# A change to a kernel

A Trainium2 kernel in raw Bass. Each change is traced through the code before it is run; then its result is given, and at the end why.

## The inputs

From the reference program:

~~~python
D_MODEL = 1024
BATCH = 1
SEQ = 256
DEPTH = 2
GROUP_WIDTH = D_MODEL // 4
HEAD_DIM = 64
N_HEADS_GROUP = GROUP_WIDTH // HEAD_DIM
D_MIX = 4 * GROUP_WIDTH
MOBA_BLOCK = 256
MOBA_TOPK = 3
MOBA_Q_CHUNK = 32
MLA_Q_RANK = 192
MLA_KV_RANK = 128
MLA_NOPE = 64
MLA_ROPE = 32
MLA_V = HEAD_DIM
MLA_QK = MLA_NOPE + MLA_ROPE
SB_Q_BLOCK = 128
SSM_HEADDIM = 64
SSM_HEADS = GROUP_WIDTH // SSM_HEADDIM
SSM_GROUPS = 2
SSM_STATE = 64
SSM_CONV = 4
SSM_CHUNK = 128
SSM_XBC = GROUP_WIDTH + 2 * SSM_GROUPS * SSM_STATE
D_FF = 2816
FFN_CONV = 3
ROPE_THETA = 10000.0
ATTN_Q_BLOCK = 128
EPS = 1e-6
MOBA_COLS = 3 * GROUP_WIDTH
MLA_COLS = MLA_Q_RANK + MLA_KV_RANK + MLA_ROPE
SB_COLS = 3 * GROUP_WIDTH
SSM_COLS = GROUP_WIDTH + SSM_XBC + SSM_HEADS
IN_COLS = MOBA_COLS + MLA_COLS + SB_COLS + SSM_COLS
CHUNK = 64
N_META = 16
META_PAD = CHUNK - N_META
A_HEADS = 8
IDX_HEADS = 8
IDX_DIM = 64
DSA_MAX_K = 256
A_QBLK = 64
B_HEADS = 8
B_VDIM = 2 * HEAD_DIM
C_HEADS = 8
C_KV_HEADS = 2
def setup_inputs(seed=0):
    out = dict(first_inputs(seed))
    for name, value in second_inputs(seed + 1).items():
        if name != "x":
            out[name + "_2"] = value
    return out
def setup_inputs(seed=0):
    import zlib
    import numpy as np
    out = dict(_drawn_inputs(seed))
    spreads = {}
    factors = {'ssm_conv_b': 3.555,
     'ffn_conv_b': 2.813,
     'ffn1_norm_2': 3.292,
     'ffn2_norm_2': 3.893,
     'ev_a_q_norm_2': 8.0,
     'ev_a_k_norm_2': 8.0,
     'od_c_q_norm_2': 8.0,
     'od_c_k_norm_2': 8.0,
     'od_c_sinks_2': 8.0,
     'od_d_scale_2': 4.419}
    for name, (base, spread) in spreads.items():
        noise = np.random.default_rng([zlib.crc32(name.encode()), seed]).standard_normal(out[name].shape)
        drawn = base * np.exp(spread * noise) if base else spread * noise
        out[name] = __import__('jax').numpy.asarray(drawn.astype(out[name].dtype))
    for name, factor in factors.items():
        out[name] = (out[name] * factor).astype(out[name].dtype)
    return out
~~~

## The kernel

This version passes the check below. Parts that the changes do not touch are left out, as marked.

~~~python
from collections import namedtuple
from contextlib import ExitStack
import numpy as np
# ... lines 4 to 9 stand in the diff
AX = mybir.AxisListType
P = 128
D = 1024
KD = D // P
SEQ = 256
META = 16
TT = SEQ + META
# ... lines 17 to 26 stand in the diff
NEG = -1e30
# ... lines 28 to 30 left out
TILES2 = [(0, 80), (80, 128), (208, 64)]
# ... lines 32 to 41 stand in the diff
    sb_z sb_na sb_l sb_sp sb_tail sb_arg sb_e sb_a
    ssm_init ssm_conv ssm_xc ssm_na ssm_l ssm_dt ssm_tr ssm_cb ssm_arg ssm_e ssm_m ssm_y
    ix_logit ix_relu ix_acc ix_ready iw_ready picked_ready
# ... lines 45 to 64 stand in the diff
    ffn(2)
    mixer(MIX_EVEN)
    ffn(3)
    ffn(4)
# ... lines 69 to 77 stand in the diff
    for name, w in widths:
# ... lines 79 to 87 left out
CC = columns([("ident", 128), ("ones", 128), ("blk", 128), ("rot", 128), ("rot_mla", 128), ("later", 128),
# ... lines 89 to 136 left out
    for kt, (t0, tl) in enumerate(TILES2):
# ... lines 138 to 145 left out
    for qt, (t0, tl) in enumerate(TILES2):
# ... lines 147 to 150 left out
def build_program(nc, wmix, wfi, wfo, wmla, params, consts, masks, xin, positions, out):
    chunks = plan_chunks()
    mix_at = {}
    at = 0
    for source, width, _ in chunks:
# ... lines 156 to 158 left out
    with ExitStack() as ctx:
        def sb(name, shape, dt=F32):
# ... lines 161 to 189 stand in the diff
        CQ, CKV, KR = G[:, 4:6, :], G[:, 6, :], G[:, 7, :]
# ... lines 191 to 196 left out
        S = Signals(*[ctx.enter_context(nc.semaphore(n)) for n in SIGNALS.split()])
        def C(name, width, rows=P):
            return con[0:rows, CC[name]:CC[name] + width]
        def A(name, i=0, rows=P):
            return par[0:rows, PC[name] + i:PC[name] + i + 1]
        ident, ones, blk = C("ident", P), C("ones", P), C("blk", P)
# ... lines 203 to 209 stand in the diff
        def norm_plan(T, n, src, ms, dst, gains=None, rows=P, width=P, one=None, over_tiles=False, rot=None,
# ... lines 211 to 239 left out
        def soft_plan(T, tiles, heads, masks, scale, head0=0, sink=False, copy_to=None):
# ... lines 241 to 256 left out
        def counter():
            seen = {}
            def upto(s, n=1):
                seen[id(s)] = seen.get(id(s), 0) + n
                return seen[id(s)]
            return upto
        def chunk_counter():
            taken = [0]
            def take(n=1):
                taken[0] += n
                return taken[0] - n
            return take
        block = ctx.enter_context(nc.Block())
        @block.sync
        def _(sp):
            sp.dma_start(X[:, :, META:TT], xin[:, 0:KD * SEQ].rearrange("p (k t) -> p k t", k=KD)).then_inc(S.x_in, 16)
# ... lines 273 to 285 stand in the diff
                    source, width, _done = chunks[c]
# ... lines 287 to 322 stand in the diff
            load_ffn(3)
            sp.wait_ge(S.picked_ready, 3)
            sp.dma_start(mask[:].rearrange("p q t -> p (q t)"), masks[1]).then_inc(S.swa_in, 16)
# ... lines 326 to 347 stand in the diff
                    for k in range(kt):
                        mm = pe.matmul(PS[0:m, bank, 0:T], w[0:rows, k, c0:c0 + m], src[0:rows, k, 0:T],
                                       start=k == 0, stop=k == kt - 1)
                return mm
# ... lines 352 to 380 left out
            def softmax(a):
                for qt, (q0, ql) in enumerate(a.tiles):
# ... lines 383 to 394 left out
                    mm.then_inc(S.sm_pt, 1)
                pe.wait_ge(S.sm_ptc, upto(S.sm_ptc))
                values(a.T, a.tiles, a.head0)
                if a.copy_to is not None:
# ... lines 399 to 404 stand in the diff
                norm_rope(moba_qk(l))
                c = take()
                w = wat(landed(c), KD, 512)
                tokens(w, 0, 512, TILES1, [(4, 0), (5, 0)]).then_inc(S.prod_done, 1)
# ... lines 409 to 471 left out
                for kt in range(2):
                    for g in range(2):
                        lo = HD * g
                        at = 256 * kt
                        mm = pe.matmul(PS[:, 4 + g, at:at + SEQ - P * kt], QK[lo:lo + HD, 2, P * kt:P * kt + P],
                                       QK[lo:lo + HD, 3, P * kt:SEQ], start=True, stop=True)
                mm.then_inc(S.ssm_cb, 1)
# ... lines 479 to 490 stand in the diff
                    norm_rope(qk2("evq" if t0 == 0 else "evk", 4, t0))
                c = take()
                tokens(wat(landed(c), KD, 512), 0, 512, TILES2, [(4, 0), (5, 0), (6, 0)]).then_inc(S.prod_done, 1)
                c = take()
                tiles(wat(landed(c), KD, 512), [(P * i, P, i) for i in range(4)], TT).then_inc(S.prod_done, 1)
# ... lines 496 to 529 left out
                for g in range(2):
                    for kt, (t0, tl) in enumerate(TILES2):
# ... lines 532 to 537 left out
                        mm.then_inc(S.rt_s, 1)
                    pe.wait_ge(S.rt_m, upto(S.rt_m))
                    for j in range(4):
                        for kt, (t0, tl) in enumerate(TILES2):
                            mm = pe.matmul(PS[:, 4 + j, t0:TT], VP[0:tl, kt, 4 * g + j, :], PT[0:tl, kt, j, t0:TT],
# ... lines 543 to 554 stand in the diff
                c = take()
                w = wat(landed(c), KD, 384)
                tiles(w, [(0, P, 0), (P, P, 1)], TT)
                tokens(w, 256, P, TILES2, [(7, 0), (7, P), (7, 2 * P)]).then_inc(S.prod_done, 1)
# ... lines 559 to 568 left out
                for g in range(4):
# ... lines 570 to 610 stand in the diff
                ffn(SEQ)
# ... lines 612 to 616 left out
            ffn(TT)
# ... lines 618 to 635 stand in the diff
                src = q.src
                if isinstance(q.src, int):
                    act.wait_ge(S.nr_raw, upto(S.nr_raw))
                    src = W0[0:q.rows, 0:q.n, 0:q.T]
                act.activation(W1[0:q.rows, 0:q.n, 0:q.T], src, ACT.Square).then_inc(S.nr_sq, 1)
# ... lines 641 to 646 left out
            def softmax(a):
                for qt, (q0, ql) in enumerate(a.tiles):
# ... lines 649 to 658 left out
                    for kt in range(qt + 1):
                        t0, tl = a.tiles[kt]
                        cp = act.copy(PT[0:tl, kt, :, q0:q0 + ql],
# ... lines 662 to 668 stand in the diff
                softmax(moba_soft())
# ... lines 670 to 672 left out
                act.copy(rawdt[:, 0:SEQ], PS[0:4, 7, 0:SEQ]).then_inc(S.kr_ready, 1)
# ... lines 674 to 681 left out
                for kt in (1, 0):
                    R = SEQ - P * kt
# ... lines 684 to 702 left out
                act.activation(ea, A(f"alog{l}", 0, 4), ACT.Exp).then_inc(S.ssm_l, 1)
                for kt in range(2):
                    R = SEQ - P * kt
                    act.wait_ge(S.ssm_arg, upto(S.ssm_arg))
# ... lines 707 to 715 stand in the diff
                norm_rope(qk2("evk", 4, 4))
# ... lines 717 to 720 left out
                act.copy(IK, PS[:, 4, 0:TT]).then_inc(S.ix_ready, 1)
# ... lines 722 to 732 left out
                for g in range(2):
                    product(take())
# ... lines 735 to 743 stand in the diff
                norm_rope(qk2("odk", 2, 4))
                product(take())
# ... lines 746 to 761 stand in the diff
                        tap = par[:, bass.ds(i * 8 + (8 * r + at + 2), 1)]
                        bias = par[:, bass.ds(i * 8 + (8 * r + at + 3), 1)]
                        ins = act.activation(W1[:, 2 * (r % 2) + j, 0:T], PS[:, 2 * r + j, 0:T], ACT.Identity, bias=bias,
# ... lines 765 to 779 stand in the diff
            act.wait_ge(S.rope_ang, 1)
            for j in range(2):
                act.activation(rope[:, 2 * j + 1, :], W1[:, j, 0:SEQ], ACT.Sin)
# ... lines 783 to 812 stand in the diff
                if q.norm:
                    if isinstance(q.src, int):
                        dve.tensor_copy(w0, PS[0:q.rows, q.src:q.src + q.n, 0:q.T]).then_inc(S.nr_raw, 1)
# ... lines 816 to 873 left out
            def copy_heads(rows, kt, head0, n, src):
# ... lines 875 to 881 stand in the diff
                product(take())
# ... lines 883 to 903 left out
                for kt in (1, 0):
                    R = SEQ - P * kt
# ... lines 906 to 944 left out
                dve.tensor_tensor_scan(acum[:, 0:SEQ], C("ones", P, 4)[:, 0:1].to_broadcast([4, SEQ]), dts[:, 0:SEQ], 0.0,
                                       ALU.mult, ALU.add).then_inc(S.ssm_dt, 1)
# ... lines 947 to 951 left out
                for kt in range(2):
                    R = SEQ - P * kt
# ... lines 954 to 970 left out
                dve.tensor_tensor(out=W0[:, 0:2, 0:SEQ], in0=W0[:, 0:2, 0:SEQ], in1=ZS[:, :, 0:SEQ],
# ... lines 972 to 983 stand in the diff
                product(take())
# ... lines 985 to 1029 left out
                for g in range(2):
# ... lines 1031 to 1038 left out
                    dve.wait_ge(S.pv_done, upto(S.pv_done))
# ... lines 1040 to 1053 stand in the diff
                product(take())
                for kt, (t0, tl) in enumerate(TILES2):
                    for g in range(2):
                        src = PS[0:tl, 7, P * kt + HD * g:P * kt + HD * g + HD].unsqueeze(1).to_broadcast([tl, 2, HD])
# ... lines 1058 to 1079 left out
                product(take())
# ... lines 1081 to 1095 stand in the diff
                            for j in range(2):
                                tap = par[:, bass.ds(i * 8 + (8 * r + PC[conv] + 4 * j + 2 - s), 1)]
                                w = W1[:, 2 * (r % 2) + j, s:T]
# ... lines 1099 to 1134 stand in the diff
            c3 = float(np.float32(two_pi - c1 - c2))
            magic = float(1.5 * 2 ** 23)
            for j in range(2):
# ... lines 1138 to 1143 left out
                chain(dve.tensor_scalar(a, a, 3.1415925, -3.1415925, ALU.min, ALU.max))
# ... lines 1145 to 1161 stand in the diff
    out[:rows] = w.reshape(k, rows, w.shape[1]).transpose(1, 0, 2)
    return out.reshape(P, -1)
def layout_weights(i):
    mix = []
    def add(w, rows=P):
        mix.append(tile_rows(w, rows).ravel())
    for l in range(DEPTH):
# ... lines 1169 to 1173 left out
        add(np.concatenate([w[:, mla:mla + 320], pad, w[:, mla + 320:mla + 352], w[:, ssm + 768:ssm + 772]], 1))
# ... lines 1175 to 1182 stand in the diff
    add(np.concatenate([w[:, 2048:2112], w[:, 2048:2112], w[:, 2112:2120]], 1))
    for c0 in range(2120, 2120 + 3072, 512):
# ... lines 1185 to 1188 left out
    add(w[:, 0:512])
# ... lines 1190 to 1203 stand in the diff
        wmla.append(np.concatenate([
# ... lines 1205 to 1210 left out
    def put(name, a, at=0):
# ... lines 1212 to 1243 left out
    wmix, wfi, wfo, wmla = layout_weights(i)
# ... lines 1245 to 1259 left out
~~~

## The check

Each version is built for the chip and then run in the instruction-level simulator with its race detector on. The run must end, and the outputs must be finite and agree with the reference within bounds. A version can fail by a data race, a semaphore race, a deadlock, NaN or inf, wrong values, a read of memory that it has not written, or a refusal by the build. The simulator fills memory that was never written with NaN and refuses most reads of bytes that still belong to an earlier tile. The race detector takes semaphore waits and drains, with what follows from them, as order. Queue order serves between TensorE's matmuls and transposes, except in the row-tile case below; on another engine it does not order a compute instruction's write after an earlier compute instruction's read, whatever the distance. It also counts as data races, when nothing orders them, two engines on one PSUM bank and 32-partition quadrant, reads included; two matmuls from different row tiles of one tiling mode into one bank and quadrant; and two Pool instructions in which different Q7 cores both read or both write the same 16 partitions, the cores being counted from each operand's start partition. A wait on an engine's compute instruction covers its earlier compute instructions. Most reads of SBUF or PSUM bytes last written under another tensor's name are refused, padding included.

## Change 1, to the kernel above

~~~diff
--- before.py
+++ after.py
@@ -4,6 +4,7 @@
 import concourse.bass as bass
 from concourse import mybir
 F32 = mybir.dt.float32
+F32R = mybir.dt.float32r
 I32 = mybir.dt.int32
 ALU = mybir.AluOpType
 ACT = mybir.ActivationFunctionType
@@ -17,10 +18,8 @@
 DEPTH = 2
 FF = 2816
 KF = FF // P
-FCH = 256
-NFI = FF // FCH
-OCH = 256
-NFO = D // OCH
+NSPLIT = KF + KD
+WIN, WOUT = KD * 2 * P, KF * P
 HD = 64
 TOPK = min(256, SEQ // 4)
 EPS = 1e-6
@@ -32,10 +31,10 @@
 NormPlan = namedtuple("NormPlan", "T n src ms dst gains rows width one over_tiles rot norm post")
 SoftPlan = namedtuple("SoftPlan", "T tiles heads masks scale head0 sink copy_to")
 SIGNALS = '''
-    con_in par_in x_in pos_in mask_in swa_in wm_in0 wm_in1 out_written wa0 wa1 wb0 wb1
+    con_in par_in x_in pos_in mask_in swa_in wm_in0 wm_in1 out_written wa0 wa1 w_hi w_lo
     dve_chain act_chain rope_ang rope_ready
-    x_done squares sumsq rstd_ready h_ready
-    prod_done silu_done act_done conv_init conv_done out_done
+    x_tile sq_tile sq_sum sumsq rstd_ready hn_half hi_half h_ready
+    prod_done ffn_done silu_done act_done conv_init conv_done
     nr_raw nr_sq nr_ms nr_rs nr_n nr_rot nr_done
     v_ready v_zero sub_done kr_ready qk_ready pv_done pv_copied
     sm_qk sm_nb sm_exp sm_p sm_pt sm_ptc
@@ -45,20 +44,17 @@
     rt_s rt_m gate_ready dx_ready pool_y mix_ready'''
 Signals = namedtuple("Signals", SIGNALS)
 def plan_chunks():
-    out, done = [], 0
-    def add(source, width, steps):
-        nonlocal done
-        done += steps
-        out.append((source, width, done))
+    out, mix, split = [], 0, 0
     def ffn(f):
-        for j in range(NFI):
-            add(("ffn", f, j), KD * 2 * FCH, 2)
-    mix = 0
+        nonlocal split
+        for j in range(NSPLIT):
+            split += 1
+            out.append((("ffn", f, j), WIN if j < KF else WOUT, ("w_lo", split)))
     def mixer(widths):
         nonlocal mix
         for w in widths:
-            add(("mix", mix), w, 1)
             mix += 1
+            out.append((("mix", mix - 1), w, ("prod_done", mix)))
     for l in range(DEPTH):
         mixer(MIX1)
         ffn(l)
@@ -69,9 +65,9 @@
     mixer(MIX_ODD)
     ffn(5)
     return out
-MIX1 = [KD * 512, KD * 512, KD * 420, KD * 512, KD * 512, KD * 256, KD * 512, KD * 512]
+MIX1 = [KD * 512, KD * 512, KD * 420, KD * 512, KD * 512, KD * 256] + [KD * 256] * 4
 MIX_EVEN = [KD * 512] * 4 + [KD * 136] + [KD * 512] * 6 + [12 * 256] * 4
-MIX_ODD = [KD * 512, KD * 384, KD * 512, 4 * 128, KD * 512, KD * 512]
+MIX_ODD = [KD * 512, KD * 384, KD * 512, 4 * 128] + [KD * 256] * 4
 WM = 2 * 384 + 4 * 96 + 256
 def columns(widths):
     at, out = 0, {}
@@ -161,29 +157,34 @@
             return ctx.enter_context(nc.sbuf_tensor(name, shape, dt))
         PS = ctx.enter_context(nc.psum_tensor("PS", [P, 8, 512], F32))
         wa = sb("wa", [P, 2, KD * 512])
-        wb = sb("wb", [P, 2, KF * OCH])
-        wm = sb("wm", [P, WM])
+        whi = [sb(f"whi{i}", [P, WOUT], F32R) for i in range(2)]
+        wlo = [sb(f"wlo{i}", [P, WOUT], F32R) for i in range(2)]
         X = sb("X", [P, KD, TT])
-        H = sb("H", [P, KD, TT])
-        hidden = sb("hidden", [P, KF, TT])
         par = sb("par", [P, PC["end"]])
         con = sb("con", [P, CC["end"]])
         mask = sb("mask", [P, 3, TT])
+        rstd = sb("rstd", [P, TT])
+        sq = sb("sq", [P, 2, TT])
+        sqsum = sb("sqsum", [P, TT])
+        W0, W1, W2 = (sb(f"W{i}", [P, 4, TT]) for i in range(3))
+        rope = sb("rope", [P, 4, SEQ])
+        small = sb("small", [P, 64])
+        with ExitStack() as ffn_ctx:
+            def sbf(name, shape, dt=F32R):
+                return ffn_ctx.enter_context(nc.sbuf_tensor(name, shape, dt))
+            Hhi, Hlo = sbf("Hhi", [P, KD, TT]), sbf("Hlo", [P, KD, TT])
+            hidhi, hidlo = sbf("hidhi", [P, KF, TT]), sbf("hidlo", [P, KF, TT])
+        wm = sb("wm", [P, WM])
+        H = sb("H", [P, KD, TT])
         picked = sb("picked", [P, 3, TT])
-        rstd = sb("rstd", [P, TT])
-        W0, W1, W2 = (sb(f"W{i}", [P, 4, TT]) for i in range(3))
         QK = sb("QK", [P, 8, TT])
         VP = sb("VP", [P, 3, 8, P])
         MIX = sb("MIX", [P, 12, TT])
         G = sb("G", [P, 8, TT])
-        posi = sb("posi", [P, SEQ], I32)
-        rope = sb("rope", [P, 4, SEQ])
-        small = sb("small", [P, 64])
-        PT = hidden[:, 0:12, :].rearrange("p (k h) t -> p k h t", k=3)
-        PB = hidden[:, 12:16, :]
-        IQ = hidden[:, 16:20, :]
-        IK = hidden[:, 20, :]
-        dts = hidden[0:4, 21, :]
+        PT = sb("PT", [P, 3, 4, TT])
+        PB = sb("PB", [P, 4, TT])
+        IQ, IK, dts = PT[:, 0, :, :], PT[:, 1, 0, :], PT[0:4, 2, 3, :]
+        posi = PT[:, 0, 0, 0:SEQ].bitcast(I32)
         rawdt, dt_, acum = G[0:4, 0, :], G[0:4, 1, :], G[0:4, 2, :]
         ea = small[0:4, 0:1]
         ZS = G[:, 4:6, :]
@@ -203,7 +204,7 @@
         def wat(slot, n, w):
             return wa[:, slot, 0:n * w].rearrange("p (k c) -> p k c", k=n)
         WA = (S.wa0, S.wa1)
-        WB = (S.wb0, S.wb1)
+        FREES = {"prod_done": S.prod_done, "w_lo": S.w_lo}
         rope64 = (C("rot", P), rope[:, 0, :], rope[:, 1, :])
         rope_mla = (C("rot_mla", 96, 96), rope[0:96, 2, :], rope[0:96, 3, :])
         rope_ret = (C("rot", P), C("rcos", TT), C("rsin", TT))
@@ -273,13 +274,13 @@
             sp.dma_start(X[:, :, 0:META], xin[:, KD * SEQ:KD * TT].rearrange("p (k t) -> p k t", k=KD)).then_inc(S.x_in, 16)
             sp.dma_start(con[:], consts).then_inc(S.con_in, 16)
             sp.dma_start(par[:], params).then_inc(S.par_in, 16)
-            sp.dma_start(posi[:], positions.to_broadcast([P, SEQ])).then_inc(S.pos_in, 16)
+            sp.dma_start(posi, positions.to_broadcast([P, SEQ])).then_inc(S.pos_in, 16)
             sp.dma_start(mask[:].rearrange("p q t -> p (q t)"), masks[0]).then_inc(S.mask_in, 16)
             take = chunk_counter()
-            take_b = chunk_counter()
             def slot_free(c):
                 if c >= 2:
-                    sp.wait_ge(S.prod_done, chunks[c - 2][2])
+                    name, value = chunks[c - 2][2]
+                    sp.wait_ge(FREES[name], value)
             def load_mix(n):
                 for _ in range(n):
                     c = take()
@@ -287,36 +288,31 @@
                     slot_free(c)
                     src = wmix[mix_at[source[1]]:mix_at[source[1]] + P * width].rearrange("(p w) -> p w", p=P)
                     sp.dma_start(wa[:, c % 2, 0:width], src).then_inc(WA[c % 2], 16)
-            def load_out(f, q):
-                b = take_b()
-                if b >= 2:
-                    sp.wait_ge(S.out_done, 2 * (b - 1))
-                sp.dma_start(wb[:, b % 2, :], wfo[f * NFO + q]).then_inc(WB[b % 2], 16)
             def load_ffn(f):
-                load_out(f, 0)
-                load_out(f, 1)
-                c = take(NFI)
-                done = chunks[c][2] - 2
-                slot_free(c)
-                with sp.Fori(0, NFI // 2) as i:
-                    for s in range(2):
-                        sp.wait_ge(S.prod_done, 4 * i + (done - 2 + 2 * s))
-                        sp.dma_start(wa[:, (c + s) % 2, :], wfi[bass.ds(i * 2 + (f * NFI + s), 1)].rearrange(
-                            "o p w -> (o p) w")).then_inc(WA[(c + s) % 2], 16)
-                slot_free(c + NFI - 1)
-                sp.dma_start(wa[:, (c + NFI - 1) % 2, :], wfi[f * NFI + NFI - 1]).then_inc(WA[(c + NFI - 1) % 2], 16)
-                load_out(f, 2)
-                load_out(f, 3)
-            def load_mla(l, c_free):
+                c = take(NSPLIT)
+                for j in range(2):
+                    slot_free(c + j)
+                    sp.dma_start(wa[:, (c + j) % 2, 0:WIN], wfi[f * KF + j]).then_inc(WA[(c + j) % 2], 16)
+                with sp.Fori(0, (KF - 2) // 4) as i:
+                    for r in range(4):
+                        slot = (c + r) % 2
+                        sp.wait_ge(S.w_lo, 4 * i + (NSPLIT * f + r + 1))
+                        sp.dma_start(wa[:, slot, 0:WIN], wfi[bass.ds(i * 4 + (f * KF + 2 + r), 1)].rearrange(
+                            "o p w -> (o p) w")).then_inc(WA[slot], 16)
+                for m in range(KD):
+                    slot_free(c + KF + m)
+                    sp.dma_start(wa[:, (c + m) % 2, 0:WOUT], wfo[f * KD + m]).then_inc(WA[(c + m) % 2], 16)
+            def load_mla(l):
                 if l:
-                    sp.wait_ge(S.prod_done, c_free)
+                    sp.wait_ge(S.ffn_done, NSPLIT * l)
                 sp.dma_start(wm[:], wmla[l]).then_inc((S.wm_in0, S.wm_in1)[l], 16)
             load_mix(2)
-            load_mla(0, 0)
+            load_mla(0)
             load_mix(len(MIX1) - 2)
             load_ffn(0)
-            load_mla(1, chunks[4][2])
-            load_mix(len(MIX1))
+            load_mix(2)
+            load_mla(1)
+            load_mix(len(MIX1) - 2)
             load_ffn(1)
             load_ffn(2)
             load_mix(len(MIX_EVEN))
@@ -326,22 +322,27 @@
             load_ffn(4)
             load_mix(len(MIX_ODD))
             load_ffn(5)
-            sp.wait_ge(S.x_done, 1 + 2 * DEPTH + 3 * DEPTH)
+            sp.wait_ge(S.x_tile, KD * 5 * DEPTH)
             sp.dma_start(out, X[:, :, META:TT]).then_inc(S.out_written, 16)
             sp.wait_ge(S.out_written, 16)
         @block.tensor
         def _(pe):
-            upto, take, take_b = counter(), chunk_counter(), chunk_counter()
-            acts = [4]
+            upto, take = counter(), chunk_counter()
+            acts, xs, ffns = [4], [0], [0]
             def landed(c):
                 pe.wait_ge(WA[c % 2], 16 * (c // 2 + 1))
                 return c % 2
             def input_norm(T):
-                pe.wait_ge(S.squares, upto(S.squares))
-                for k in range(KD):
-                    mm = pe.matmul(PS[:, 7, 0:T], ones, H[:, k, 0:T], start=k == 0, stop=k == KD - 1)
-                mm.then_inc(S.sumsq, 1)
-                pe.wait_ge(S.h_ready, upto(S.h_ready))
+                pe.wait_ge(S.sq_sum, upto(S.sq_sum, KD))
+                pe.matmul(PS[:, 7, 0:T], ones, sqsum[:, 0:T], start=True, stop=True).then_inc(S.sumsq, 1)
+            def project_out(T, kt):
+                for j in range(KD // 2):
+                    c = take()
+                    w = wat(landed(c), kt, 256)
+                    if j >= 2:
+                        pe.wait_ge(S.x_tile, xs[0] + 2 * j - 2)
+                    tiles(w, [(P * i, P, (2 * j + i) % 4) for i in range(2)], T, src=MIX, kt=kt).then_inc(S.prod_done, 1)
+                xs[0] += KD
             def tiles(w, cuts, T, src=None, kt=KD, rows=P):
                 src = H if src is None else src
                 for c0, m, bank in cuts:
@@ -399,6 +400,7 @@
                     pe.wait_ge(S.pv_copied, upto(S.pv_copied))
             def mixer1(l):
                 input_norm(SEQ)
+                pe.wait_ge(S.h_ready, upto(S.h_ready))
                 c = take()
                 w = wat(landed(c), KD, 512)
                 tiles(w, [(P * i, P, i) for i in range(4)], SEQ).then_inc(S.prod_done, 1)
@@ -479,12 +481,10 @@
                 pe.wait_ge(S.ssm_m, upto(S.ssm_m, 2))
                 values(SEQ, TILES1, 0)
                 norm_rope(ssm_out(l))
-                for j in range(2):
-                    c = take()
-                    w = wat(landed(c), KD, 512)
-                    tiles(w, [(P * i, P, 4 * j + i) for i in range(4)], SEQ, src=MIX).then_inc(S.prod_done, 1)
+                project_out(SEQ, KD)
             def even():
                 input_norm(TT)
+                pe.wait_ge(S.h_ready, upto(S.h_ready))
                 for t0 in (0, 4):
                     c = take()
                     tiles(wat(landed(c), KD, 512), [(P * i, P, i) for i in range(4)], TT).then_inc(S.prod_done, 1)
@@ -543,12 +543,10 @@
                                            start=kt == 0, stop=kt == 2)
                     mm.then_inc(S.pv_done, 1)
                     norm_rope(ret_out(g))
-                for j in range(4):
-                    c = take()
-                    tiles(wat(landed(c), 12, 256), [(P * i, P, 2 * j + i) for i in range(2)], TT, src=MIX, kt=12
-                          ).then_inc(S.prod_done, 1)
+                project_out(TT, 12)
             def odd():
                 input_norm(TT)
+                pe.wait_ge(S.h_ready, upto(S.h_ready))
                 c = take()
                 tiles(wat(landed(c), KD, 512), [(P * i, P, i) for i in range(4)], TT).then_inc(S.prod_done, 1)
                 norm_rope(qk2("odq", 4, 0))
@@ -570,41 +568,49 @@
                     mm = pe.matmul(PS[:, g, 0:TT], w[:, g, :], W2[:, g, :], start=True, stop=True)
                 mm.then_inc(S.prod_done, 1)
                 pe.wait_ge(S.mix_ready, upto(S.mix_ready))
-                for j in range(2):
-                    c = take()
-                    tiles(wat(landed(c), KD, 512), [(P * i, P, 4 * j + i) for i in range(4)], TT, src=MIX
-                          ).then_inc(S.prod_done, 1)
+                project_out(TT, KD)
+            def product3(o, hi, lo, xhi, xlo, first, last):
+                pe.matmul(o, hi, xhi, start=first, stop=False)
+                pe.matmul(o, hi, xlo, start=False, stop=False)
+                return pe.matmul(o, lo, xhi, start=False, stop=last)
             def ffn(T):
                 input_norm(T)
-                c = take(NFI)
-                def pair(slot, i2, r, free):
-                    pe.wait_ge(S.act_done, free)
-                    w = wat(slot, KD, 2 * FCH)
-                    for bank, c0 in ((2 * r, P * i2), (2 * r + 1, FCH + P * i2)):
+                take(NSPLIT)
+                n = ffns[0]
+                def pair(i, r, second_half=None):
+                    pe.wait_ge(S.w_lo, i + (n + r + 1))
+                    pe.wait_ge(S.act_done, i + (acts[0] + r - 3))
+                    hi, lo = (w[r % 2][:, 0:WIN].rearrange("p (k c) -> p k c", k=KD) for w in (whi, wlo))
+                    for j in range(2):
                         for k in range(KD):
-                            mm = pe.matmul(PS[:, bank, 0:T], w[:, k, c0:c0 + P], H[:, k, 0:T], start=k == 0,
-                                           stop=k == KD - 1)
-                    mm.then_inc(S.prod_done, 1)
-                with pe.Fori(0, NFI // 2) as i:
-                    for s in range(2):
-                        pe.wait_ge(WA[(c + s) % 2], 16 * i + 16 * ((c + s) // 2 + 1))
-                        for i2 in range(2):
-                            r = 2 * s + i2
-                            pair((c + s) % 2, i2, r, 4 * i + (acts[0] + r - 3))
-                slot = landed(c + NFI - 1)
-                for i2 in range(2):
-                    pair(slot, i2, i2, acts[0] + KF - 2 + i2 - 3)
+                            if second_half is not None and j == 0 and k == KD // 2:
+                                pe.wait_ge(S.h_ready, second_half)
+                            mm = product3(PS[:, 2 * r + j, 0:T], hi[:, k, P * j:P * j + P], lo[:, k, P * j:P * j + P],
+                                          Hhi[:, k, 0:T], Hlo[:, k, 0:T], k == 0, k == KD - 1)
+                    mm.then_inc(S.ffn_done, 1)
+                pe.wait_ge(S.h_ready, upto(S.h_ready))
+                h_all = upto(S.h_ready)
+                with pe.Fori(0, KF // 4) as i:
+                    for r in range(4):
+                        pair(4 * i, r, h_all if r == 0 else None)
+                for r in range(2):
+                    pair(KF - 2, r)
                 acts[0] += KF
-                pe.wait_ge(S.act_done, acts[0])
-                for q in range(NFO):
-                    b = take_b()
-                    pe.wait_ge(WB[b % 2], 16 * (b // 2 + 1))
-                    w = wb[:, b % 2, :].rearrange("p (k c) -> p k c", k=KF)
-                    for i2 in range(2):
+                with pe.Fori(0, 2) as i:
+                    for r in range(4):
+                        pe.wait_ge(S.w_lo, 4 * i + (n + KF + r + 1))
+                        pe.wait_ge(S.x_tile, 4 * i + (xs[0] - 4 + r + 1)) if xs[0] >= 4 else None
+                        hi, lo = (w[r % 2][:, 0:WOUT].rearrange("p (k c) -> p k c", k=KF) for w in (whi, wlo))
                         for k in range(KF):
-                            mm = pe.matmul(PS[:, 2 * q + i2, 0:T], w[:, k, P * i2:P * i2 + P], hidden[:, k, 0:T],
-                                           start=k == 0, stop=k == KF - 1)
-                        mm.then_inc(S.out_done, 1)
+                            if r == 0 and k == 0:
+                                pe.wait_ge(S.act_done, acts[0] - 2)
+                            if r == 0 and k == KF - 2:
+                                pe.wait_ge(S.act_done, acts[0])
+                            mm = product3(PS[:, r, 0:T], hi[:, k, :], lo[:, k, :], hidhi[:, k, 0:T], hidlo[:, k, 0:T],
+                                          k == 0, k == KF - 1)
+                        mm.then_inc(S.ffn_done, 1)
+                xs[0] += KD
+                ffns[0] += NSPLIT
             pe.wait_ge(S.con_in, 16)
             for l in range(DEPTH):
                 mixer1(l)
@@ -618,18 +624,35 @@
         @block.scalar
         def _(act):
             upto, take = counter(), chunk_counter()
-            acts = [4]
+            acts, ffns = [4], [0]
             def chain(ins):
                 ins.then_inc(S.act_chain, 1)
                 act.wait_ge(S.act_chain, upto(S.act_chain))
             def product(c):
-                act.wait_ge(S.prod_done, chunks[c][2])
-            def input_norm(T, t0):
-                act.wait_ge(S.x_done, upto(S.x_done))
-                act.activation(H[:, :, 0:T], X[:, :, t0:t0 + T], ACT.Square).then_inc(S.squares, 1)
+                act.wait_ge(S.prod_done, chunks[c][2][1])
+            def square(T, t0, m):
+                act.wait_ge(S.x_tile, upto(S.x_tile))
+                count = upto(S.sq_tile)
+                if count > 2:
+                    act.wait_ge(S.sq_sum, count - 2)
+                act.activation(sq[:, m % 2, 0:T], X[:, m, t0:t0 + T], ACT.Square).then_inc(S.sq_tile, 1)
+            def reciprocal_root(T):
                 act.wait_ge(S.sumsq, upto(S.sumsq))
                 chain(act.activation(rstd[:, 0:T], PS[:, 7, 0:T], ACT.Ln, bias=C("eps", 1), scale=1.0 / D))
                 act.activation(rstd[:, 0:T], rstd[:, 0:T], ACT.Exp, scale=-0.5).then_inc(S.rstd_ready, 1)
+            def round_chunk(c, n, width, i=0):
+                slot = c % 2
+                act.wait_ge(WA[slot], 8 * i + 16 * (c // 2 + 1))
+                if n >= 2:
+                    act.wait_ge(S.ffn_done, i + (n - 1))
+                act.copy(whi[n % 2][:, 0:width], wa[:, slot, 0:width]).then_inc(S.w_hi, 1)
+            def finish(T, t0, tail, following):
+                for m in tail:
+                    square(T, t0, m)
+                reciprocal_root(T)
+                if following is not None:
+                    round_input(T)
+                    round_chunk(following[0] + 1, following[1] + 1, WIN)
             def norm_rope(q):
                 if not q.norm:
                     return
@@ -662,7 +685,6 @@
                                       PS[0:tl, 4 + kt, :].rearrange("p (h q) -> p h q", h=4)[:, :, 0:ql])
                     cp.then_inc(S.sm_ptc, 1)
             def mixer1(l):
-                input_norm(SEQ, META)
                 take()
                 norm_rope(moba_qk(l))
                 take()
@@ -707,9 +729,8 @@
                     act.activation(W1[:, :, 0:R], W0[:, :, 0:R], ACT.Exp).then_inc(S.ssm_e, 1)
                 act.wait_ge(S.ssm_y, upto(S.ssm_y))
                 norm_rope(ssm_out(l))
-                take(2)
+                project_out(SEQ, META)
             def even():
-                input_norm(TT, 0)
                 take()
                 norm_rope(qk2("evq", 4, 0))
                 take()
@@ -735,9 +756,8 @@
                     act.activation(G[:, 4 * g:4 * g + 4, :], PS[:, 4 * g:4 * g + 4, 0:TT], ACT.Silu).then_inc(S.gate_ready, 1)
                 for g in range(2):
                     norm_rope(ret_out(g))
-                take(4)
+                project_out(TT, 0)
             def odd():
-                input_norm(TT, 0)
                 take()
                 norm_rope(qk2("odq", 4, 0))
                 take()
@@ -746,16 +766,22 @@
                 act.copy(IQ[:, :, :], PS[:, 0:4, 0:TT]).then_inc(S.dx_ready, 1)
                 softmax(swa_soft(0))
                 softmax(swa_soft(1))
-                take(3)
-            def ffn(T, t0, conv=None):
-                input_norm(T, t0)
-                c = take(NFI)
-                done = chunks[c][2] - 2
+                take()
+                project_out(TT, 0)
+            def project_out(T, t0):
+                c = take(KD // 2) + KD // 2
+                for m in range(4):
+                    square(T, t0, m)
+                round_chunk(c, ffns[0], WIN)
+                finish(T, t0, range(4, 8), (c, ffns[0]))
+            def ffn(T, nxt, conv=None):
+                c, n = take(NSPLIT), ffns[0]
+                ffns[0] += NSPLIT
                 def pair(i, r):
-                    act.wait_ge(S.prod_done, i + (done + r + 1))
+                    act.wait_ge(S.ffn_done, i + (n + r + 1))
                     act.wait_ge(S.act_done, i + (acts[0] + r - 1))
                     if conv is None:
-                        act.activation(W0[:, r % 2, 0:T], PS[:, 2 * r, 0:T], ACT.Silu).then_inc(S.silu_done, 1)
+                        act.activation(W2[:, r % 2, 0:T], PS[:, 2 * r, 0:T], ACT.Silu).then_inc(S.silu_done, 1)
                         return
                     for j in range(2):
                         at = PC[conv] + 4 * j
@@ -765,15 +791,30 @@
                                              scale=tap)
                     ins.then_inc(S.conv_init, 1)
                     act.wait_ge(S.conv_done, i + (convs[0] + r + 1))
-                    act.activation(W0[:, r % 2, 0:T], W1[:, 2 * (r % 2), 0:T], ACT.Silu).then_inc(S.silu_done, 1)
-                with act.Fori(0, NFI // 2) as i:
+                    act.activation(W2[:, r % 2, 0:T], W1[:, 2 * (r % 2), 0:T], ACT.Silu).then_inc(S.silu_done, 1)
+                with act.Fori(0, KF // 4) as i:
                     for r in range(4):
+                        round_chunk(c + r + 2, n + r + 2, WIN, 4 * i)
                         pair(4 * i, r)
                 for r in range(2):
+                    round_chunk(c + KF + r, n + KF + r, WOUT)
                     pair(KF - 2, r)
                 acts[0] += KF
                 if conv is not None:
                     convs[0] += KF
+                for m in range(KD - 1):
+                    if m < KD - 2:
+                        round_chunk(c + KF + m + 2, n + KF + m + 2, WOUT)
+                    elif nxt and nxt[2]:
+                        round_chunk(c + NSPLIT, n + NSPLIT, WIN)
+                    if nxt:
+                        square(nxt[0], nxt[1], m)
+                if nxt:
+                    finish(nxt[0], nxt[1], [KD - 1], (c + NSPLIT, n + NSPLIT) if nxt[2] else None)
+            def round_input(T):
+                for j, w in enumerate((W0, W1)):
+                    act.wait_ge(S.hn_half, upto(S.hn_half))
+                    act.copy(Hhi[:, 4 * j:4 * j + 4, 0:T], w[:, :, 0:T]).then_inc(S.hi_half, 1)
             convs = [0]
             act.wait_ge(S.par_in, 16)
             act.wait_ge(S.con_in, 16)
@@ -783,30 +824,79 @@
                 ins = act.activation(rope[:, 2 * j, :], W2[:, j, 0:SEQ], ACT.Sin, bias=C("halfpi", 1), scale=-1.0)
             ins.then_inc(S.rope_ready, 1)
             upto(S.rope_ang)
+            act.wait_ge(S.x_in, 32)
+            for m in range(KD):
+                count = upto(S.sq_tile)
+                if count > 2:
+                    act.wait_ge(S.sq_sum, count - 2)
+                act.activation(sq[:, m % 2, 0:SEQ], X[:, m, META:TT], ACT.Square).then_inc(S.sq_tile, 1)
+            reciprocal_root(SEQ)
             for l in range(DEPTH):
                 mixer1(l)
-                ffn(SEQ, META, f"fconv{l}")
-            ffn(TT, 0)
+                ffn(SEQ, (SEQ, META, False) if l < DEPTH - 1 else (TT, 0, True), f"fconv{l}")
+            ffn(TT, (TT, 0, False))
             even()
-            ffn(TT, 0)
-            ffn(TT, 0)
+            ffn(TT, (TT, 0, True))
+            ffn(TT, (TT, 0, False))
             odd()
-            ffn(TT, 0)
+            ffn(TT, None)
         @block.vector
         def _(dve):
             upto, take = counter(), chunk_counter()
-            acts, convs, silus = [4], [0], [0]
+            acts, convs, silus, ffns = [4], [0], [0], [0]
             def chain(ins):
                 ins.then_inc(S.dve_chain, 1)
                 dve.wait_ge(S.dve_chain, upto(S.dve_chain))
             def product(c):
-                dve.wait_ge(S.prod_done, chunks[c][2])
+                dve.wait_ge(S.prod_done, chunks[c][2][1])
             def input_norm(T, t0, gain):
                 dve.wait_ge(S.rstd_ready, upto(S.rstd_ready))
                 for k in range(KD):
                     ins = dve.scalar_tensor_tensor(out=H[:, k, 0:T], in0=X[:, k, t0:t0 + T], scalar=A(gain, k),
                                                    in1=rstd[:, 0:T], op0=ALU.mult, op1=ALU.mult)
                 ins.then_inc(S.h_ready, 1)
+            def input_norm_split(T, t0, gain, c, n):
+                dve.wait_ge(S.rstd_ready, upto(S.rstd_ready))
+                for j, w in enumerate((W0, W1)):
+                    for k in range(4):
+                        ins = dve.scalar_tensor_tensor(out=w[:, k, 0:T], in0=X[:, 4 * j + k, t0:t0 + T],
+                                                       scalar=A(gain, 4 * j + k), in1=rstd[:, 0:T], op0=ALU.mult,
+                                                       op1=ALU.mult)
+                    ins.then_inc(S.hn_half, 1)
+                for j, w in enumerate((W0, W1)):
+                    dve.wait_ge(S.hi_half, upto(S.hi_half))
+                    dve.tensor_tensor(out=Hlo[:, 4 * j:4 * j + 4, 0:T], in0=w[:, :, 0:T],
+                                      in1=Hhi[:, 4 * j:4 * j + 4, 0:T].bitcast(F32), op=ALU.subtract).then_inc(S.h_ready, 1)
+                rest_of_chunk(c, n, WIN)
+            def rest_of_chunk(c, n, width, i=0):
+                dve.wait_ge(S.w_hi, i + (n + 1))
+                dve.tensor_tensor(out=wlo[n % 2][:, 0:width], in0=wa[:, c % 2, 0:width],
+                                  in1=whi[n % 2][:, 0:width].bitcast(F32), op=ALU.subtract).then_inc(S.w_lo, 1)
+            def clear_sum(T):
+                dve.memset(sqsum[:, 0:T], 0.0).then_inc(S.dve_chain, 1)
+                dve.wait_ge(S.dve_chain, upto(S.dve_chain))
+            def add_square(T):
+                count = upto(S.sq_tile)
+                dve.wait_ge(S.sq_tile, count)
+                dve.tensor_tensor(out=sqsum[:, 0:T], in0=sqsum[:, 0:T], in1=sq[:, (count - 1) % 2, 0:T],
+                                  op=ALU.add).then_inc(S.sq_sum, 1)
+                dve.wait_ge(S.sq_sum, count)
+            def add_tile(m, T, t0, scale):
+                x = X[:, m, t0:t0 + T]
+                dve.scalar_tensor_tensor(out=x, in0=PS[:, m % 4, 0:T], scalar=scale, in1=x, op0=ALU.mult,
+                                         op1=ALU.add).then_inc(S.x_tile, 1)
+            def project_out(T, t0):
+                c = 0
+                clear_sum(T)
+                for j in range(KD // 2):
+                    c = take()
+                    product(c)
+                    for i in range(2):
+                        add_tile(2 * j + i, T, t0, 1.0)
+                    for i in range(2):
+                        add_square(T)
+                    if j == 1:
+                        rest_of_chunk(c + 3, ffns[0], WIN)
             def norm_rope(q):
                 w0, w1, w2 = (w[0:q.rows, 0:q.n, 0:q.T] for w in (W0, W1, W2))
                 tail = q.rot or q.post is not None
@@ -875,7 +965,11 @@
                 s = src.rearrange("p (h d) -> p h d", h=n)
                 dve.tensor_copy(VP[0:rows, kt, head0:head0 + n:2, 0:HD], s[:, 0:n:2, :])
                 return dve.tensor_copy(VP[0:rows, kt, head0 + 1:head0 + n:2, HD:P], s[:, 1:n:2, :])
+            def clear_values():
+                dve.memset(VP[:], 0.0).then_inc(S.v_zero, 1)
+                dve.wait_ge(S.v_zero, upto(S.v_zero))
             def mixer1(l):
+                clear_values()
                 input_norm(SEQ, META, f"mixg{l}")
                 product(take())
                 norm_rope(moba_qk(l))
@@ -972,12 +1066,9 @@
                                   op=ALU.mult).then_inc(S.ssm_y, 1)
                 dve.wait_ge(S.ssm_y, upto(S.ssm_y))
                 norm_rope(ssm_out(l))
-                for j in range(2):
-                    product(take())
-                    xs = X[:, 4 * j:4 * j + 4, META:TT]
-                    ins = dve.tensor_tensor(out=xs, in0=xs, in1=PS[:, 4 * j:4 * j + 4, 0:SEQ], op=ALU.add)
-                ins.then_inc(S.x_done, 1)
+                project_out(SEQ, META)
             def even():
+                clear_values()
                 input_norm(TT, 0, "mix2g0")
                 product(take())
                 norm_rope(qk2("evq", 4, 0))
@@ -1040,14 +1131,9 @@
                     if g == 0:
                         dve.wait_ge(S.gate_ready, upto(S.gate_ready, 2))
                     norm_rope(ret_out(g))
-                for j in range(4):
-                    product(take())
-                    xs = X[:, 2 * j:2 * j + 2, :]
-                    ins = dve.tensor_tensor(out=xs, in0=xs, in1=PS[:, 2 * j:2 * j + 2, 0:TT], op=ALU.add)
-                ins.then_inc(S.x_done, 1)
+                project_out(TT, 0)
             def odd():
-                dve.memset(VP[:], 0.0).then_inc(S.v_zero, 1)
-                dve.wait_ge(S.v_zero, upto(S.v_zero))
+                clear_values()
                 input_norm(TT, 0, "mix2g1")
                 product(take())
                 norm_rope(qk2("odq", 4, 0))
@@ -1081,15 +1167,12 @@
                 for g in range(4):
                     ins = dve.tensor_scalar(MIX[:, 4 + g, :], PS[:, g, 0:TT], A("dscale", g), None, ALU.mult)
                 ins.then_inc(S.mix_ready, 1)
-                for j in range(2):
-                    product(take())
-                    xs = X[:, 4 * j:4 * j + 4, :]
-                    ins = dve.tensor_tensor(out=xs, in0=xs, in1=PS[:, 4 * j:4 * j + 4, 0:TT], op=ALU.add)
-                ins.then_inc(S.x_done, 1)
-            def ffn(T, t0, gain, scale, conv=None):
-                input_norm(T, t0, gain)
-                take(NFI)
-                def pair(i, r, at):
+                project_out(TT, 0)
+            def ffn(T, t0, gain, scale, nxt, conv=None):
+                c, n = take(NSPLIT), ffns[0]
+                ffns[0] += NSPLIT
+                input_norm_split(T, t0, gain, c + 1, n + 1)
+                def pair(i, r, hi, lo):
                     if conv is not None:
                         dve.wait_ge(S.conv_init, i + (convs[0] + r + 1))
                         for s in (1, 2):
@@ -1099,36 +1182,50 @@
                                 ins = dve.scalar_tensor_tensor(out=w, in0=PS[:, 2 * r + j, 0:T - s], scalar=tap, in1=w,
                                                                op0=ALU.mult, op1=ALU.add)
                             if s == 1:
-                                ins.then_inc(S.dve_chain, 1)
-                                dve.wait_ge(S.dve_chain, i + (chains[0] + r + 1))
+                                link(ins, i, r, 0)
                         ins.then_inc(S.conv_done, 1)
                     dve.wait_ge(S.silu_done, i + (silus[0] + r + 1))
                     up = PS[:, 2 * r + 1, 0:T] if conv is None else W1[:, 2 * (r % 2) + 1, 0:T]
-                    dve.tensor_tensor(out=at, in0=W0[:, r % 2, 0:T], in1=up, op=ALU.mult).then_inc(S.act_done, 1)
-                chains = [upto(S.dve_chain, 0)]
-                with dve.Fori(0, NFI // 2) as i:
+                    full = W2[:, 2 + r % 2, 0:T]
+                    link(dve.tensor_tensor(out=full, in0=W2[:, r % 2, 0:T], in1=up, op=ALU.mult), i, r, per - 2)
+                    link(dve.tensor_copy(hi, full), i, r, per - 1)
+                    dve.tensor_tensor(out=lo, in0=full, in1=hi.bitcast(F32), op=ALU.subtract).then_inc(S.act_done, 1)
+                per = 2 if conv is None else 3
+                chained = upto(S.dve_chain, 0)
+                def link(ins, i, r, step):
+                    ins.then_inc(S.dve_chain, 1)
+                    dve.wait_ge(S.dve_chain, per * i + (chained + per * r + step + 1))
+                with dve.Fori(0, KF // 4) as i:
                     for r in range(4):
-                        pair(4 * i, r, hidden[:, bass.ds(4 * i + r, 1), 0:T].rearrange("p o t -> p (o t)"))
+                        rest_of_chunk(c + r + 2, n + r + 2, WIN, 4 * i)
+                        hi, lo = (t[:, bass.ds(4 * i + r, 1), 0:T].rearrange("p o t -> p (o t)") for t in (hidhi, hidlo))
+                        pair(4 * i, r, hi, lo)
                 for r in range(2):
-                    pair(KF - 2, r, hidden[:, KF - 2 + r, 0:T])
+                    rest_of_chunk(c + KF + r, n + KF + r, WOUT)
+                    pair(KF - 2, r, hidhi[:, KF - 2 + r, 0:T], hidlo[:, KF - 2 + r, 0:T])
+                upto(S.dve_chain, per * KF)
                 silus[0] += KF
                 if conv is not None:
                     convs[0] += KF
-                    upto(S.dve_chain, KF)
+                if nxt:
+                    clear_sum(nxt[0])
                 for m in range(KD):
-                    dve.wait_ge(S.out_done, upto(S.out_done))
-                    xs = X[:, m, t0:t0 + T]
-                    ins = dve.scalar_tensor_tensor(out=xs, in0=PS[:, m, 0:T], scalar=scale, in1=xs, op0=ALU.mult,
-                                                   op1=ALU.add)
-                ins.then_inc(S.x_done, 1)
-            for h in range(0, 8, 2):
-                dve.memset(VP[:, :, h:h + 2, :], 0.0).then_inc(S.act_done, 1)
+                    if m < KD - 2:
+                        rest_of_chunk(c + KF + m + 2, n + KF + m + 2, WOUT)
+                    elif m == KD - 2 and nxt and nxt[1]:
+                        rest_of_chunk(c + NSPLIT, n + NSPLIT, WIN)
+                    dve.wait_ge(S.ffn_done, n + KF + m + 1)
+                    add_tile(m, T, t0, scale)
+                    if nxt:
+                        add_square(nxt[0])
+            for m in range(4):
+                dve.memset(W0[:, m, :], 0.0).then_inc(S.act_done, 1)
             dve.wait_ge(S.act_done, 4)
             dve.wait_ge(S.con_in, 16)
             dve.wait_ge(S.par_in, 16)
             dve.wait_ge(S.pos_in, 16)
             pos, turns, ang, mag = W0[:, 0, 0:SEQ], W0[:, 1, 0:SEQ], W1, W2
-            chain(dve.tensor_copy(pos, posi[:]))
+            chain(dve.tensor_copy(pos, posi))
             two_pi = 2 * np.pi
             c1 = 6.28125
             c2 = float(np.float32(int((two_pi - c1) * 2 ** 20) / 2 ** 20))
@@ -1145,17 +1242,18 @@
                 ins = dve.scalar_tensor_tensor(out=m, in0=a, scalar=-1.0, in1=a, op0=ALU.mult, op1=ALU.max)
             ins.then_inc(S.rope_ang, 1)
             dve.wait_ge(S.rope_ready, 1)
-            dve.wait_ge(S.x_in, 32)
-            dve.memset(rstd[:], 0.0).then_inc(S.x_done, 1)
+            clear_sum(SEQ)
+            for m in range(KD):
+                add_square(SEQ)
             for l in range(DEPTH):
                 mixer1(l)
-                ffn(SEQ, META, f"ffng{l}", 1.0, conv=f"fconv{l}")
-            ffn(TT, 0, "ffn1g0", 0.5)
+                ffn(SEQ, META, f"ffng{l}", 1.0, (SEQ, False) if l < DEPTH - 1 else (TT, True), conv=f"fconv{l}")
+            ffn(TT, 0, "ffn1g0", 0.5, (TT, False))
             even()
-            ffn(TT, 0, "ffn2g0", 0.5)
-            ffn(TT, 0, "ffn1g1", 0.5)
+            ffn(TT, 0, "ffn2g0", 0.5, (TT, True))
+            ffn(TT, 0, "ffn1g1", 0.5, (TT, False))
             odd()
-            ffn(TT, 0, "ffn2g1", 0.5)
+            ffn(TT, 0, "ffn2g1", 0.5, None)
 def tile_rows(w, rows=P):
     k = w.shape[0] // rows
     out = np.zeros((P, k, w.shape[1]), w.dtype)
@@ -1175,8 +1273,8 @@
         add(w[:, sbk:sbk + 512])
         add(w[:, ssm:ssm + 512])
         add(w[:, ssm + 512:ssm + 768])
-        for j in range(2):
-            add(i["w_out"][l][:, 512 * j:512 * j + 512])
+        for j in range(4):
+            add(i["w_out"][l][:, 256 * j:256 * j + 256])
     w = i["ev_w_in_2"][0]
     for c0 in (0, 512, 1024, 1536):
         add(w[:, c0:c0 + 512])
@@ -1190,14 +1288,14 @@
     add(np.concatenate([w[:, 512:576]] * 2 + [w[:, 576:640]] * 2 + [w[:, 640:768]], 1))
     add(w[:, 768:1280])
     add(i["od_d_mix_2"][0].transpose(1, 0, 2).reshape(P, 512))
-    for j in range(2):
-        add(i["od_w_out_2"][0][:, 512 * j:512 * j + 512])
+    for j in range(4):
+        add(i["od_w_out_2"][0][:, 256 * j:256 * j + 256])
     ins = [i["ffn_w_in"][0], i["ffn_w_in"][1], i["ffn1_w_in_2"][0], i["ffn2_w_in_2"][0], i["ffn1_w_in_2"][1], i["ffn2_w_in_2"][1]]
     outs = [i["ffn_w_out"][0], i["ffn_w_out"][1], i["ffn1_w_out_2"][0], i["ffn2_w_out_2"][0], i["ffn1_w_out_2"][1],
             i["ffn2_w_out_2"][1]]
-    wfi = np.stack([tile_rows(np.concatenate([w[:, FCH * j:FCH * j + FCH], w[:, FF + FCH * j:FF + FCH * j + FCH]], 1))
-                    for w in ins for j in range(NFI)])
-    wfo = np.stack([tile_rows(w[:, OCH * j:OCH * j + OCH]) for w in outs for j in range(NFO)])
+    wfi = np.stack([tile_rows(np.concatenate([w[:, P * j:P * j + P], w[:, FF + P * j:FF + P * j + P]], 1))
+                    for w in ins for j in range(KF)])
+    wfo = np.stack([tile_rows(w[:, P * j:P * j + P]) for w in outs for j in range(KD)])
     wmla = []
     for l in range(DEPTH):
         kv = i["mla_w_ukv"][l].reshape(P, 4, 128)
~~~

### Trace

1. The diff in its order.
 - Import: F32R. Constants: NSPLIT = 22 + 8 = 30, WIN = 2048, WOUT = 2816.
 - Signals: `x_tile`, `sq_tile`, `sq_sum`, `w_hi`, `w_lo`, `ffn_done`, `hn_half`, `hi_half` come in; `x_done`, `squares`, `out_done`, `wb0/1` go.
 - `plan_chunks`: each chunk names the semaphore that frees it. MIX1 has 10 chunks, MIX_ODD 8.
 - Memory: `wb` and `hidden` go; `whi`, `wlo`, `sq`, `sqsum` come; Hhi/Hlo/hidhi/hidlo share bytes with wm..PT; IQ, IK, dts, posi become views of PT.
 - sync: every FFN chunk goes through `wa`; `load_mla` waits on `ffn_done`.
 - tensor: one sum matmul to bank 7; `project_out` on banks 0-3; three-product FFN, output on banks 0-3.
 - scalar: per-tile squares, weight rounding, W2 for Silu.
 - vector: residual parts, per-tile adds, `clear_values` in every mixer.
 - host: weights recut in 256 and 128 columns.

2. Space. The fixed part is 32768 (wa) + 45056 (whi, wlo) + 8704 + 3264 + 1088 + 2176 + 1088 + 13056 + 4096 + 256 = 111552 bytes, plus par and con. The FFN overlay is 65280, the mixer overlay 77760, so 189312. The old listing's buffers sum to about 193600 plus the same par and con. It shrinks, so space closes.

3. Chunk loading. Can a `wa` slot be overwritten early? Chunk j of an FFN in the loop waits `4 * i + (NSPLIT * f + r + 1)`: at f = 0, i = 0, r = 0, chunk 2 waits w_lo 1; at i = 4, r = 3, chunk 21 waits 20, the release of chunk 19. Output chunk 22 waits w_lo 21. The residual subtraction follows `w_hi`, so both readers of `wa` are finished. Landed counts in `round_chunk` step `8 * i` with i = 4 per trip, 32 for two loads per slot. This matches.

4. Overlay. Is `wm` for l = 1 written while Hhi is live? `sp.wait_ge(S.ffn_done, NSPLIT * l)` waits for 30, the last output product of FFN 0. VP is cleared after the vector engine waited for ffn_done n + 30, so the matmuls reading hidhi are past. Hhi is written after `hn_half`, which follows the projection products through x_tile, sq_sum, sumsq and rstd_ready. Closed.

5. IQ on PT. Indexer reads in `even` precede softmax, since the picked mask feeds it. In `odd`, `act.copy(IQ...)` comes before both softmaxes that write PT; whether the vector engine reads IQ before them lies in omitted lines. Left open.

6. `project_out`. Does it stall? Vector at j = 1 needs the next FFN's first chunk, whose DMA waits for prod_done of projection chunk j = 2. PE at j = 2 waits x_tile xs + 2, the two tiles of j = 0, already done. PE at j = 3 waits xs + 4, the tiles of j = 1, added before the residual. Scalar's four squares wait at most `count - 2` sums. No cycle. Banks 0 and 1 are rewritten only after their tiles are added.

7. FFN rounding slots. `round_chunk` n waits ffn_done n - 1, so whi slot n % 2 is free of product n - 2; wlo follows through w_hi. For output tile m, chunk n + 22 + m + 2 waits n + 22 + m + 1, tile m done. Closed. The next FFN's first chunk waits ffn_done n + 29, tile 6, while PE tile 7 needs only w_lo n + 30. No cycle.

8. FFN pair banks. Pair p uses banks 2r and 2r + 1 with r = p % 4. The wait is `i + (acts[0] + r - 3)`; with acts[0] = 4 pair p waits act_done p + 1. The four memsets of W0 count first, so that is pair p - 4 finished. Pair 4 waits 5: pair 0 done. Correct. The last pairs 20 and 21 run with r = 0 and 1: banks 0, 1 and 2, 3.

9. FFN output banks. Tile 0 writes `PS[:, r, 0:T]` with r = 0, bank 0, all 128 partitions. Pair 20 has its gate half in that same bank 0. Is pair 20 read out before the first output matmul? After `acts[0] += KF`, acts[0] = 26. The line
`if r == 0 and k == 0: pe.wait_ge(S.act_done, acts[0] - 2)` waits for 24. Minus the four memsets that is 20 pairs, namely 0 to 19. Pair 20 signals 25. The wait for 26 stands only at k == KF - 2, sixty matmuls later. For hidden rows 0..19 the early wait is right; for the bank it is two short.

10. Does another wait cover pair 20? PE also waits `w_lo, 4 * i + (n + KF + r + 1)`, n + 23 for tile 0. The vector engine raises that in its closing loop, in `rest_of_chunk(c + KF + r, n + KF + r, WOUT)` at r = 0, before `pair(KF - 2, 0, ...)`. That residual waits `w_hi` n + 23, raised by scalar's `round_chunk(c + KF + r, ...)`, also before scalar's pair 20. So w_lo n + 23 covers reads up to pair 19 only.
 The x_tile wait is skipped at xs[0] < 4; in FFN 0 xs[0] is 8 and it asks for 5, a tile of the earlier projection. PE's own pair 21 waits w_lo n + 22 and act_done 22, both older still.

11. What collides. In FFN 0 scalar's pair 20 runs `act.activation(W1[:, 2 * (r % 2) + j, 0:T], PS[:, 2 * r + j, 0:T], ...)` on banks 0 and 1, and vector reads `PS[:, 2 * r + j, 0:T - s]` for s = 1, 2. Both follow ffn_done n + 21. PE goes on with pair 21 and then may start `product3(PS[:, 0, 0:T], ..., first=True)`, with no semaphore path from those reads to that write. The 48 matmuls of pair 21 make an actual overlap less likely, yet time is not order to the detector. The PSUM page of the Trainium skill says that the hardware does not arbitrate two engines on one bank and quadrant, and that such a pair must be guarded by bank. The same hole recurs in the five later FFNs; without conv the scalar Silu reads bank 0 directly.

12. Tiles 1 to 3 come after the wait for 26, in PE order, and are safe. Output tiles 4 to 7 wait x_tile for the tile four back, also safe.

13. New operands. Scalar copy and vector copy and subtract write F32R in SBUF, the high parts read back through `.bitcast(F32)` under the same name; moving sizes 256 and 272 fit one bank. Nothing printed suggests a refusal. In W2, Silu slot r % 2 waits for act_done of pair p - 2, so it is free.

14. Weighing. The unordered bank 0 write against the reads of pair 20 exists in the semaphore graph on every schedule and is met in FFN 0. The IQ view of PT is only possible and comes later, in `odd`. The forecast is a data race in the first FFN, between the first output matmul and the last but one pair's reads of bank 0.

Verdict before the run: it fails with a data race (chance of passing: 5 in 100).

### Result

The version failed with a data race.

~~~text
PsumBankConflict: PSUM bank conflict (core 0): PE WRITE(PS) and the earlier DVE READ(PS) both use PSUM bank 0, partitions 0-31, and nothing orders them: the earlier instruction is DVE instruction #355 and engine PE is only synchronized with DVE instructions through #354.
Prior Instruction I-8262 : DVE TensorScalarPtr wait:S[conv_init]>=21 out=[dt.float32@W1_set+1:[[1088, 128], [1, 255]]] in=[dt.float32@PS_set:[[4096, 128], [1, 255]], dt.float32@par_set+216:[[526, 128], [1, 1]], dt.float32@W1_set+1:[[1088, 128], [1, 255]]] op0=AluOpType.mult reverse0=False op1=AluOpType.add reverse1=False apply_transpose=False is_tensor_scalar_addr=False is_scalar_tensor_tensor=True is_tensor_tensor_scan=False negate_second_output=False 
Current Instruction I-1339 :  PE Matmult wait:S[act_done]>=24 out=[dt.float32@PS_set:[[4096, 128], [1, 256]]] in=[dt.float32r@hidhi_set:[[5984, 128], [1, 256]], dt.float32r@whi0_set:[[2816, 128], [1, 128]]] start_tensor_calc=True stop_tensor_calc=False tile_size=(128, 128) tile_position=(0, 0) 
~~~

## Trying a fix

Steps 9 to 11 found this: DVE #355, `conv_init` 21, is pair 20's bank 0 read, and PE's `act_done` 24 stops at pair 19. With tile 0 in bank 0, the repair is to count pair 20, at 25; tile 0 needs no more, since pair 21 holds banks 2 and 3.

~~~diff
--- before.py
+++ after.py
@@ -604,5 +604,5 @@
                         for k in range(KF):
                             if r == 0 and k == 0:
-                                pe.wait_ge(S.act_done, acts[0] - 2)
+                                pe.wait_ge(S.act_done, acts[0] - 1)
                             if r == 0 and k == KF - 2:
                                 pe.wait_ge(S.act_done, acts[0])
~~~

The wait becomes 25, which pair 20's last vector instruction raises after both of its banks are read; scalar's reads precede it through `conv_init` or `silu_done`. Tile 1 follows the wait for 26. Pair 20 needs only products already issued and weight chunks already under way, so no cycle arises. The same line serves all six FFNs. The remaining risk is a second fault hidden later, above all the IQ view of PT in `odd`. Chance of passing: 82 in 100.

The patched version passed the check.

The run confirms the wait for 25 in FFN 0; by the same line, pair 20 is counted in the five later FFNs. The patched version was not run on a chip. This cures the fault with the smallest `act_done` count that covers pair 20. It orders a little more than bank 0 needs, since 25 also waits for the vector work after the last read of that bank: tile 0 gives up its overlap with pair 20's vector work but may still start before pair 21's finishes. Waiting for `acts[0]` at k == 0 would also cure it, giving up that overlap too.

## Why change 1 failed

The deciding rule, that two engines must not be left unordered on one bank and quadrant, stands in the message and in the PSUM page of the Trainium skill. The kernel before the change ran `pe.wait_ge(S.act_done, acts[0])` ahead of all output matmuls, so every pair had been read out before bank 0 was written again. A chip is harmed where the accesses overlap, or where the write comes before pair 20's reads of the same columns; pair 21's 48 matmuls may hide it (not run).

The trace in hindsight. Step 9 decided it, and step 10 ruled out the `w_lo` and `x_tile` waits as cover. Step 9 also holds a false figure: it calls the early wait "two short" for the bank, but bank 0 is freed by pair 20, which signals 25, so the wait for 24 is one short. Step 5 rested on left-out lines; the patched version keeps the same PT views, so its pass settles that doubt for the simulator. The recurrence in the five later FFNs follows from the printed code, but the failing run stopped before them.

To carry over. When a wait is split so that an accumulation starts before its last inputs are ready, check the early wait against the readers of the output's PSUM bank as well as against the operands first consumed.
